# A change to a kernel

A Trainium2 kernel in Tile. Each change is traced through the code before it is run; then its result is given, and at the end why.

## The reference

~~~python
import math
import jax, jax.numpy as jnp
from jax import lax
import numpy as np
D_MODEL = 1024
BATCH = 1
SEQ = 4096
DEPTH = 1
N_META = 16
D_MIX = D_MODEL
HEAD_DIM = 64
D_FOX = D_MIX // 2
D_RWKV = D_MIX - D_FOX
H_FOX = D_FOX // HEAD_DIM
H_RWKV = D_RWKV // HEAD_DIM
RANK_W = 64
RANK_A = 64
Q_BLOCK = 128
NORM_EPS = 1e-6
GN_EPS = 64e-5
NEG_INF = -1e30
FOX_SIZES = (D_FOX, D_FOX, D_FOX, H_FOX, D_FOX)
RWKV_SIZES = (D_RWKV, D_RWKV, D_RWKV, RANK_W, RANK_A, D_RWKV)
D_FOX_IN = sum(FOX_SIZES)
D_RWKV_IN = sum(RWKV_SIZES)
D_IN = D_FOX_IN + D_RWKV_IN
D_SHIFT = 3 * D_RWKV + RANK_W + RANK_A
kernel_name = "hymba_fox_rwkv7_hybrid_block"
def _split(p, sizes):
    offs = [int(o) for o in np.cumsum(sizes)[:-1]]
    return jnp.split(p, offs, axis=-1)
def rmsnorm(x, w):
    xf = x.astype(jnp.float32)
    y = xf * lax.rsqrt(jnp.mean(xf * xf, axis=-1, keepdims=True) + NORM_EPS)
    return (y * w.astype(jnp.float32)).astype(x.dtype)
def _heads(t, n_heads):
    b, l, _ = t.shape
    return t.reshape(b, l, n_heads, -1).transpose(0, 2, 1, 3)
def _fox_block(q, k, v, cq, ck, q_start):
    qb, kb = q.shape[2], k.shape[2]
    s = jnp.einsum('bhqd,bhkd->bhqk', q, k).astype(jnp.float32) / math.sqrt(HEAD_DIM)
    s = s + cq[..., :, None] - ck[..., None, :]
    q_pos = q_start + jnp.arange(qb)
    k_pos = jnp.arange(kb)
    s = jnp.where(k_pos[None, :] <= q_pos[:, None], s, NEG_INF)
    p = jax.nn.softmax(s, axis=-1)
    return jnp.einsum('bhqk,bhkd->bhqd', p, v.astype(jnp.float32))
def fox_branch(p, b_f):
    b, l, _ = p.shape
    q, k, v, fl, z = _split(p, FOX_SIZES)
    q, k, v = _heads(q, H_FOX), _heads(k, H_FOX), _heads(v, H_FOX)
    log_f = jax.nn.log_sigmoid(fl.astype(jnp.float32) + b_f.astype(jnp.float32))
    c = jnp.cumsum(log_f, axis=1).transpose(0, 2, 1)
    n_real = l - N_META
    bounds = [(0, N_META)] + [(N_META + i * Q_BLOCK, min(N_META + (i + 1) * Q_BLOCK, l))
                              for i in range(-(-n_real // Q_BLOCK))]
    outs = [_fox_block(q[:, :, s0:s1], k[:, :, :s1], v[:, :, :s1], c[:, :, s0:s1], c[:, :, :s1], s0)
            for (s0, s1) in bounds]
    o = jnp.concatenate(outs, axis=2).transpose(0, 2, 1, 3).reshape(b, l, D_FOX)
    return (o * jax.nn.silu(z.astype(jnp.float32))).astype(p.dtype)
def _rwkv7_step(S, inp):
    r_t, w_t, k_t, v_t, a_t, b_t = inp
    sa = jnp.einsum('bhij,bhj->bhi', S, a_t)
    S = S * w_t[:, :, None, :] + sa[..., None] * b_t[:, :, None, :] + v_t[..., None] * k_t[:, :, None, :]
    y = jnp.einsum('bhij,bhj->bhi', S, r_t)
    return S, y
def rwkv_branch(p, mu, w0, w_up, a0, a_up, k_k, k_a, r_k, gn_w, gn_b):
    b, l, _ = p.shape
    f32 = jnp.float32
    ps, z = p[..., :D_SHIFT], p[..., D_SHIFT:]
    prev = jnp.pad(ps, ((0, 0), (1, 0), (0, 0)))[:, :-1]
    ps = (ps + mu * (prev - ps)).astype(f32)
    r, k, v, wd, ad = _split(ps, (D_RWKV, D_RWKV, D_RWKV, RANK_W, RANK_A))
    w = -jax.nn.softplus(-(w0.astype(f32) + jnp.tanh(wd) @ w_up.astype(f32))) - 0.5
    decay = jnp.exp(-jnp.exp(w))
    a = jax.nn.sigmoid(a0.astype(f32) + ad @ a_up.astype(f32))
    kk = (k * k_k.astype(f32)).reshape(b, l, H_RWKV, HEAD_DIM)
    kk = kk * lax.rsqrt(jnp.sum(kk * kk, axis=-1, keepdims=True) + 1e-12)
    k = k * (1.0 + (a - 1.0) * k_a.astype(f32))
    hd = lambda t: t.reshape(b, l, H_RWKV, HEAD_DIM)
    r, k, v, decay, a = hd(r), hd(k), hd(v), hd(decay), hd(a)
    a_vec, b_vec = -kk, kk * a
    tm = lambda t: jnp.moveaxis(t, 1, 0)
    S0 = jnp.zeros((b, H_RWKV, HEAD_DIM, HEAD_DIM), f32)
    _, y = lax.scan(_rwkv7_step, S0, (tm(r), tm(decay), tm(k), tm(v), tm(a_vec), tm(b_vec)))
    y = jnp.moveaxis(y, 0, 1)
    mean = jnp.mean(y, axis=-1, keepdims=True)
    var = jnp.mean(jnp.square(y - mean), axis=-1, keepdims=True)
    y = ((y - mean) * lax.rsqrt(var + GN_EPS)).reshape(b, l, D_RWKV)
    y = y * gn_w.astype(f32) + gn_b.astype(f32)
    bonus = jnp.sum(r * k * r_k.astype(f32), axis=-1, keepdims=True) * v
    y = y + bonus.reshape(b, l, D_RWKV)
    return (y * jax.nn.silu(z.astype(f32))).astype(p.dtype)
def setup_inputs(seed: int = 0) -> dict:
    key = jax.random.key(seed)
    ks = jax.random.split(key, 20)
    nrm = jax.random.normal
    x = nrm(ks[0], (BATCH, SEQ, D_MODEL), jnp.float32)
    meta = nrm(ks[1], (N_META, D_MODEL), jnp.float32)
    norm_w = 1.0 + 0.1 * nrm(ks[2], (DEPTH, D_MODEL), jnp.float32)
    w_in = nrm(ks[3], (DEPTH, D_MODEL, D_IN), jnp.float32) * D_MODEL ** -0.5
    b_f = jax.random.uniform(ks[4], (DEPTH, H_FOX), jnp.float32, 1.0, 5.0)
    mu_shift = jax.random.uniform(ks[5], (DEPTH, D_SHIFT), jnp.float32)
    w0 = jax.random.uniform(ks[6], (DEPTH, D_RWKV), jnp.float32, -7.0, -1.0)
    w_up = 0.5 * nrm(ks[7], (DEPTH, RANK_W, D_RWKV), jnp.float32) * RANK_W ** -0.5
    a0 = 0.5 * nrm(ks[8], (DEPTH, D_RWKV), jnp.float32)
    a_up = 0.5 * nrm(ks[9], (DEPTH, RANK_A, D_RWKV), jnp.float32) * RANK_A ** -0.5
    k_k = 0.85 + 0.05 * nrm(ks[10], (DEPTH, D_RWKV), jnp.float32)
    k_a = 1.0 + 0.05 * nrm(ks[11], (DEPTH, D_RWKV), jnp.float32)
    r_k = 0.1 * nrm(ks[12], (DEPTH, H_RWKV, HEAD_DIM), jnp.float32)
    gn_w = 1.0 + 0.1 * nrm(ks[13], (DEPTH, D_RWKV), jnp.float32)
    gn_b = 0.02 * nrm(ks[14], (DEPTH, D_RWKV), jnp.float32)
    w_out = nrm(ks[15], (DEPTH, D_MIX, D_MODEL), jnp.float32) * D_MIX ** -0.5
    final_norm_w = 1.0 + 0.1 * nrm(ks[16], (D_MODEL,), jnp.float32)
    return {"x": x, "meta": meta, "norm_w": norm_w, "w_in": w_in, "b_f": b_f,
            "mu_shift": mu_shift, "w0": w0, "w_up": w_up, "a0": a0, "a_up": a_up,
            "k_k": k_k, "k_a": k_a, "r_k": r_k, "gn_w": gn_w, "gn_b": gn_b,
            "w_out": w_out, "final_norm_w": final_norm_w}
def reference(x, meta, norm_w, w_in, b_f, mu_shift, w0, w_up, a0, a_up, k_k, k_a, r_k,
              gn_w, gn_b, w_out, final_norm_w):
    b = x.shape[0]
    h = jnp.concatenate([jnp.broadcast_to(meta[None].astype(x.dtype), (b, N_META, x.shape[-1])), x], axis=1)
    for l in range(DEPTH):
        u = rmsnorm(h, norm_w[l])
        p = u @ w_in[l]
        p_fox, p_rwkv = p[..., :D_FOX_IN], p[..., D_FOX_IN:]
        y_fox = fox_branch(p_fox, b_f[l])
        y_rwkv = rwkv_branch(p_rwkv, mu_shift[l], w0[l], w_up[l], a0[l], a_up[l],
                             k_k[l], k_a[l], r_k[l], gn_w[l], gn_b[l])
        h = h + jnp.concatenate([y_fox, y_rwkv], axis=-1) @ w_out[l]
    h = rmsnorm(h, final_norm_w)
    return h[:, N_META:]
_drawn_inputs = setup_inputs
def setup_inputs(seed=0):
    import zlib
    import numpy as np
    out = dict(_drawn_inputs(seed))
    spreads = {}
    factors = {'w_up': 7.347, 'gn_b': 7.808}
    for name, (base, spread) in spreads.items():
        noise = np.random.default_rng([zlib.crc32(name.encode()), seed]).standard_normal(out[name].shape)
        drawn = base * np.exp(spread * noise) if base else spread * noise
        out[name] = __import__('jax').numpy.asarray(drawn.astype(out[name].dtype))
    for name, factor in factors.items():
        out[name] = (out[name] * factor).astype(out[name].dtype)
    return out
~~~

## The kernel

This version passes the check below. Parts that the changes do not touch are left out, as marked.

~~~python
import math
from contextlib import ExitStack
import concourse.bass as bass
import concourse.tile as tile
from concourse import mybir
from concourse._compat import with_exitstack
F32 = mybir.dt.float32
F32R = mybir.dt.float32r
F16 = mybir.dt.float16
BF16 = mybir.dt.bfloat16
AF = mybir.ActivationFunctionType
ALU = mybir.AluOpType
PSUM = bass.MemoryType.PSUM
DRAM = bass.MemoryType.DRAM
P = 128
# ... lines 16 to 18 left out
HD = 64
NB = 256
C = 32
# ... lines 22 to 28 left out
NRG = 13
U_SCALE = 2.0 ** 10
W_SCALE = 2.0 ** 15
UNSCALE = 1.0 / (U_SCALE * W_SCALE)
QK_SCALE = 2.0 ** 10
PR = (300000, 290000, 295000, 100000, 3000, 97000, 100000, 3000)
NREST = 26
SEG = 1024
CH = 1024
NHL, NSP = 6, 9
HEADS = (4, 5, 0, 1, 2, 3, 6, 7)
POOL_SHARE = 60
# ... lines 41 to 46 stand in the diff
P_SHIFT = 15 * math.log(2.0)
class Ordered:
    def __init__(self, tc, eng):
        self.tc, self.eng, self.mode, self.last = tc, eng, None, None
        self.info = mybir.DependencyInfo(mybir.DependencyClass.NoSync, mybir.DependencyReason.DATA)
    def __getattr__(self, name):
        f = getattr(self.eng, name)
        if self.mode is None or name in ("dma_start", "dma_start_transpose"):
            return f
        def call(*args, **kw):
            r = f(*args, **kw)
            if self.mode == "note":
                self.last = r.ins
            elif self.last is not None:
                self.tc.add_manual_dep(r.ins, self.last.name, self.info, reason="order")
            return r
        return call
@with_exitstack
def hymba_kernel(ctx: ExitStack, tc, x, meta, norm_w, w_in, b_f, mu_shift, w0, w_up, a0, a_up,
                 k_k, k_a, r_k, gn_w, gn_b, w_out, final_norm_w, out, stop_after=None):
    nc = tc.nc
    SEQ = x.shape[0]
    T = SEQ + N_META
    NFULL = SEQ // NB
    NT = SEQ // P
    TP = SEQ + P
    G, SP = nc.gpsimd, nc.sync
# ... lines 74 to 81 stand in the diff
            mm(o, l, r, k == 0, k == 23)
            if k % QM == QM - 1 and (n == NB or k == 23):
                yield QM * n / NB * (1 if n == NB else 24 / QM) / 48
    def bc(ap, shape):
        return ap.to_broadcast(shape)
    const = ctx.enter_context(tc.tile_pool(name="const", bufs=1, side="left"))
    dram = ctx.enter_context(tc.tile_pool(name="dram", bufs=1, space=DRAM))
    NBLK = NFULL + 1
    u_d = [dram.tile([P, 2, KT, NB], F16, name=f"u_d{b}") for b in range(NBLK)]
    yr_d = dram.tile([4, P, TP], F32, name="yr_d")
    ident = const.tile([P, P], F32, name="ident")
    G.memset(ident, 1.0)
    G.affine_select(out=ident, in_=ident, pattern=[[-1, P]], compare_op=ALU.is_equal, fill=0.0,
                    base=0, channel_multiplier=1)
    tri = const.tile([P, P], F32, name="tri")
    G.memset(tri, 1.0)
    G.affine_select(out=tri, in_=tri, pattern=[[1, P]], compare_op=ALU.is_ge, fill=0.0,
                    base=0, channel_multiplier=-1)
# ... lines 100 to 111 left out
    A.activation(epsv[:, 0:1], half[:, 0:1], AF.Exp)
# ... lines 113 to 115 left out
    def prep_weights(pools, ranges, WU, n_out, nb_out=None, width=P):
# ... lines 117 to 119 left out
        for (c0, ncol) in ranges:
            if pieces and sum(m for (_, m) in pieces[-1][1]) + ncol <= width:
# ... lines 122 to 125 left out
        def load(off, cols):
            n = sum(m for (_, m) in cols)
# ... lines 128 to 134 left out
            A.activation(WU[:, 1, :, off:off + n].bitcast(BF16), wst[:, :, :n], AF.Square)
            return wst
        for (off, cols) in pieces:
            wst = load(off, cols)
            yield 1
            n = sum(m for (_, m) in cols)
# ... lines 141 to 144 left out
            for g in range(ng):
                m = min(P, n - g * P)
                for kt in range(KT):
                    mm(pss[:m, g:g + 1], sq[:, kt, g * P:g * P + m], onesb[:, 0:1], kt == 0, kt == KT - 1)
# ... lines 149 to 152 left out
            for g in range(ng):
                m = min(P, n - g * P)
                V.tensor_scalar(out=ss[:m, g:g + 1], in0=pss[:m, g:g + 1], scalar1=1e-30, scalar2=None,
                                op0=ALU.add)
# ... lines 157 to 161 left out
            for g in range(ng):
                m = min(P, n - g * P)
                mm(psb[:, 0, g * P:g * P + m], bc(sc[:, g:g + 1], [P, P]), ident[:, :m])
                if nb_out is not None:
                    mm(psb[:, 1, g * P:g * P + m], bc(n_out[:, g0 + g:g0 + g + 1], [P, P]), ident[:, :m])
# ... lines 167 to 169 left out
            if nb_out is not None:
                V.tensor_copy(nb_out[:, off:off + n], psb[:, 1, :n])
            A.activation(WU[:, 0, :, off:off + n], wst[:, :, :n], AF.Copy)
# ... lines 173 to 200 left out
    wp1 = ls.enter_context(tc.tile_pool(name="wp1", bufs=4, side="left"))
# ... lines 202 to 204 left out
    with ExitStack() as rs:
        def rpool(name, bufs, **kw):
            return rs.enter_context(tc.tile_pool(name=name, bufs=bufs, side="right", **kw))
# ... lines 208 to 212 left out
        ps_chz = rpool("ps_chz", 2, space=PSUM)
# ... lines 214 to 218 left out
        with ExitStack() as st0:
# ... lines 220 to 222 left out
            def load_x(bi):
                b, t0, n = blocks[bi]
                xts[bi] = []
                for s in range(-(-n // P)):
# ... lines 227 to 230 left out
                    for (o, k, src) in h_rows(t0 + s * P, m):
                        (A if bi < 2 else SP).dma_start(xt[o:o + k, :], src)
                    xts[bi].append(xt)
            def make_u(bi):
                b, t0, n = blocks[bi]
                if 0 < bi < NBLK - 1:
                    load_x(bi + 1)
                u = (fi if bi < 2 else xp).tile([P, 2, KT, NB], F16, tag="u", name="u")
                for s, xt in enumerate(xts.pop(bi)):
# ... lines 240 to 242 left out
                    A.activation(xs[:, 1, :], xt, AF.Square, scale=2.0 ** -5, accum_out=ss)
                    V.tensor_scalar(out=ss, in0=ss, scalar1=NORM_EPS, scalar2=U_SCALE ** -2,
                                    op0=ALU.add, op1=ALU.mult)
                    G.tensor_tensor(out=rst, in0=ss, in1=half[:, 0:1], op=ALU.pow)
                    A.activation(xs[:, 0, :], xt, AF.Copy, scale=rst)
# ... lines 248 to 259 left out
            def prep_R(j, q=A):
                n = min(256, NRG * P - j * 256)
                wR.append(wunit(wp1 if j < 3 else wp2))
                g = slice(2 * j, 2 * j + n // P)
                c0 = COL_R + 256 * j
                pools = (wprep, (ps_mm, "mm"), V if j == 0 else G, 2, lambda: q)
                ranges, width = ([(c0, P), (c0 + P, P)], P) if j == 0 else ([(c0, n)], 256)
                for _ in prep_weights(pools, ranges, wR[j], nR[:, g], width=width):
# ... lines 268 to 286 left out
            kkT = pvec(k_k[0], "kkT")
            kaT = pvec(k_a[0], "kaT")
            rkT = pvec(r_k[0].rearrange("h d -> (h d)"), "rkT")
# ... lines 290 to 293 left out
            ka1 = wr.tile([P, 4], F32, name="ka1")
            ka2 = wr.tile([P, 4], F32, name="ka2")
            G.tensor_scalar(out=ka1, in0=kaT, scalar1=0.5, scalar2=None, op0=ALU.mult)
            G.tensor_scalar(out=ka2, in0=kaT, scalar1=-0.5, scalar2=1.0, op0=ALU.mult, op1=ALU.add)
# ... lines 298 to 310 left out
            for hp in range(2):
                q0 = 64 * hp
# ... lines 313 to 318 left out
            xinit = wr.tile([P, 8, C], BF16, name="xinit")
            G.memset(xinit, 1.0)
            for q in range(4):
                G.affine_select(out=xinit[32 * q:32 * q + 32], in_=xinit[32 * q:32 * q + 32],
                                pattern=[[-1, 8], [1, C]], compare_op=ALU.is_equal, fill=0.0,
# ... lines 324 to 331 left out
            for _ in prep_weights((wprep, (ps_mm, "mm"), G, 2, lambda: A), [(COL_FL, 8)], WF, nfl, nflb, width=256):
# ... lines 333 to 338 left out
            for bi in range(3, NBLK):
                make_u(bi)
        fq = SP
        big = rpool("big", 3)
        tmpp = rpool("tmpp", 1)
        S = tmpp.tile([P, 4, HD], F32, tag="S", name="S0", bufs=3)
        V.memset(S, 0.0)
        def load_u(bi):
            b, t0, n = blocks[bi]
# ... lines 348 to 352 left out
            fq.dma_start(u, u_d[b])
            return u
        u_tail = fi.tile([P, 2, KT, C], F16, name="u_tail", bufs=1)
        SP.dma_start(u_tail, u_d[NFULL][:, :, :, :C])
        phases = [[0, 1]] + [[b] for b in range(2, NFULL - 2)] + [[NFULL - 2, NFULL - 1, NFULL]]
        cars = [None] * 7
        width = [NB if n == NB else C for (_, _, n) in blocks]
        def in_proj(bi, u, j):
            t0, n = blocks[bi][1], width[bi]
            m = 1 if j == 6 else 2
            g = slice(2 * j, 2 * j + m)
            ps = ps_in.tile([P, 2, NB], F32, tag="in", name="ps_in")
            prt = fi.tile([P, 2, NB], F32, tag="prt", name="prt")
            for i in range(m):
                yield from acc(ps[:, i, :n], [(wR[j][:, w, kt, i * P:(i + 1) * P], u[:, h, kt, :n])
                                              for kt in range(KT) for (w, h) in PARTS])
            for i in range(m):
                A.activation(prt[:, i, :n], ps[:, i, :n], AF.Copy, scale=s1[:, 2 * j + i:2 * j + i + 1])
                V.scalar_tensor_tensor(out=prt[:, i, 1:n], in0=ps[:, i, 0:n - 1],
                                       scalar=s2[:, 2 * j + i:2 * j + i + 1],
                                       in1=prt[:, i, 1:n], op0=ALU.mult, op1=ALU.add)
            if cars[j] is not None:
                V.tensor_tensor(out=prt[:, :m, 0], in0=prt[:, :m, 0], in1=cars[j][:, :m], op=ALU.add)
            if n == NB:
                cars[j] = prj.tile([P, 2], F32, tag=f"car{j}", name="car")
                V.tensor_tensor(out=cars[j][:, :m], in0=ps[:, :m, n - 1], in1=s2[:, g], op=ALU.mult)
            SP.dma_start(p_d[g, :, t0:t0 + n].rearrange("g p t -> p g t"), prt[:, :m, :n])
        wpools = (f1, (ps_in, "in"), V, 1, lambda: fq)
        def qk_weights(p, w, pool):
            wqk, n = wunit(pool), f1.tile([P, 2], F32, tag="n", name="fn")
            yield from prep_weights(wpools, [(COL_Q + p * P, P), (COL_K + p * P, P)], wqk, n)
            g = f1.tile([P, 1], F32, tag="g", name="fg")
            V.tensor_tensor(out=g, in0=n[:, 0:1], in1=n[:, 1:2], op=ALU.mult)
            V.tensor_scalar(out=g, in0=g, scalar1=HD ** -0.5, scalar2=None, op0=ALU.mult)
            psg = ps_in.tile([P, 4], F32, tag="in", name="psg")
            mm(psg[:, 0:1], blk, g)
            mm(psg[:, 1:3], bc(g, [P, P]), blk2h)
            gs = f1.tile([P, 4], F32, tag="gs", name="gs")
            V.tensor_scalar(out=gs[:, 0:3], in0=psg[:, 0:3], scalar1=1e-8, scalar2=None, op0=ALU.max)
            sq = fi.tile([P, 1], F32, tag="sqs", name="sqs", bufs=4)
            V.reciprocal(sq, gs[:, 0:1])
            V.tensor_tensor(out=sq, in0=sq, in1=g, op=ALU.mult)
            V.tensor_scalar(out=sq, in0=sq, scalar1=UNSCALE * QK_SCALE, scalar2=None, op0=ALU.mult)
            sc, isc = scs[:, p, 0], scs[:, p, 1]
            V.tensor_scalar(out=sc, in0=gs[:, 1:3], scalar1=QK_SCALE ** -2, scalar2=None, op0=ALU.mult)
            V.reciprocal(isc, sc)
            V.tensor_scalar(out=isc, in0=isc, scalar1=-1.0, scalar2=None, op0=ALU.mult)
            w.update(wqk=wqk, sq=sq)
        def vz_weights(p, w, pool):
            wvz, n = wunit(pool), f1.tile([P, 2], F32, tag="n", name="fn")
            nb = fi.tile([P, 2 * P], F32, tag="nb", name="fnb", bufs=3)
            yield from prep_weights(wpools, [(COL_V + p * P, P), (COL_ZF + p * P, P)], wvz, n, nb)
            V.tensor_scalar(out=nb[:, 0:P], in0=nb[:, 0:P], scalar1=0.5 / QK_SCALE, scalar2=None, op0=ALU.mult)
            V.tensor_scalar(out=nb[:, P:], in0=nb[:, P:], scalar1=UNSCALE, scalar2=None, op0=ALU.mult)
            w.update(wvz=wvz, nb=nb)
        def qk_block(p, w, bi, u):
            b, t0, n = blocks[bi]
# ... lines 410 to 415 left out
            for j in range(2):
                s = w["sq"] if j == 0 else UNSCALE * QK_SCALE
                A.activation(qk[:, 3 * j, :n], ps[:, j, :n], AF.Copy, scale=s)
# ... lines 419 to 421 left out
            fq.dma_start(qk_d[p][:, :, t0:t0 + n].rearrange("a p t -> p a t"), qk[:, :, :n])
        def vz_block(p, w, bi, u):
            b, t0, n = blocks[bi]
# ... lines 425 to 431 left out
            vt = fi.tile([P, 2, 2, 2, HD], F16, tag="vt", name="vt")
            pv = ps[:m, :ns, 0:P].rearrange("p s (h d) -> p s h d", d=HD)
            A.activation(vt[:m, :ns, :, 0, :], pv, AF.Copy, scale=UNSCALE * QK_SCALE)
# ... lines 435 to 437 left out
            fq.dma_start(v_d[p][t0:t0 + n].rearrange("(s t) e -> t s e", t=m),
# ... lines 439 to 443 left out
            A.activation(th[:m, :ns], zt[:m, :ns], AF.Tanh, scale=0.5)
            V.scalar_tensor_tensor(out=zt[:m, :ns], in0=th[:m, :ns], scalar=1.0, in1=zt[:m, :ns],
                                   op0=ALU.add, op1=ALU.mult)
            V.tensor_tensor(out=zt[:m, :ns], in0=zt[:m, :ns], in1=bc(nb[:m, 0:P].unsqueeze(1), [m, ns, P]),
                            op=ALU.mult)
            fq.dma_start(zf_d[p][t0:t0 + n].rearrange("(s t) e -> t s e", t=m), zt[:m, :ns])
        def fl_block(bi, u):
            b, t0, n = blocks[bi]
# ... lines 452 to 462 left out
        def gate_weights(j, w, pool):
            w["wz"] = wunit(pool)
            yield from prep_weights(wpools, [(COL_ZR + 256 * j, P), (COL_ZR + 256 * j + P, P)], w["wz"],
                                    zn[:, 2 * j:2 * j + 2])
            V.tensor_scalar(out=zn[:, 2 * j:2 * j + 2], in0=zn[:, 2 * j:2 * j + 2], scalar1=0.5 * UNSCALE,
                            scalar2=None, op0=ALU.mult)
        def gate_block(w, j, bi, u):
            b, t0, n = blocks[bi]
# ... lines 471 to 476 left out
            for g in range(2):
                A.activation(zt[:, g, :n], ps[:, g, :n], AF.Copy, scale=zn[:, 2 * j + g:2 * j + g + 1])
                A.activation(th[:, g, :n], ps[:, g, :n], AF.Tanh, scale=zn[:, 2 * j + g:2 * j + g + 1])
            V.scalar_tensor_tensor(out=zt[:, :, :n], in0=th[:, :, :n], scalar=1.0, in1=zt[:, :, :n],
                                   op0=ALU.add, op1=ALU.mult)
            fq.dma_start(zr_d[2 * j:2 * j + 2, :, t0:t0 + n].rearrange("g p t -> p g t"), zt[:, :, :n])
        def forget():
# ... lines 484 to 487 left out
            V.tensor_tensor(out=lf, in0=lf, in1=bc(bfb.unsqueeze(1), [P, NJ, 8]), op=ALU.add)
            V.scalar_tensor_tensor(out=e, in0=xx, scalar=-1.0, in1=xx, op0=ALU.mult, op1=ALU.max)
            A.activation(e, e, AF.Exp, scale=-1.0)
            acc = e
            V.tensor_scalar(out=s, in0=e, scalar1=2.0, scalar2=None, op0=ALU.add)
# ... lines 493 to 495 left out
            V.tensor_scalar(out=acc, in0=s2_, scalar1=2.0 / 15, scalar2=2.0 / 13, op0=ALU.mult, op1=ALU.add)
            for dd in (11, 9, 7, 5, 3, 1):
                V.tensor_tensor(out=acc, in0=acc, in1=s2_, op=ALU.mult)
                V.tensor_scalar(out=acc, in0=acc, scalar1=2.0 / dd, scalar2=None, op0=ALU.add)
# ... lines 500 to 504 left out
            for j0 in range(0, NJ, 2):
                k = min(2, NJ - j0)
                psc = ps_in.tile([8, 2, P], F32, tag="in", name="fpsc")
                for j in range(k):
                    mm(psc[:, j], lf[:, j0 + j], tri)
                row = t1k()[:8]
                for j in range(k):
                    V.tensor_scalar(out=row[:, j * P:(j + 1) * P], in0=psc[:, j],
                                    scalar1=last[:, 0:1] if j == 0 else row[:, j * P - 1:j * P],
                                    scalar2=None, op0=ALU.add)
                last = f1.tile([8, 2], F32, tag="rowl", name="rowl")
                V.tensor_copy(last[:, 0:1], row[:, k * P - 1:k * P])
                SP.dma_start(c_d[:, j0 * P:(j0 + k) * P], row[:, :k * P])
                yield 0.1
        wd = [{} for _ in range(6)]
# ... lines 520 to 566 stand in the diff
            for i in range(4):
                yield from run_pass(i)
        fill = projections()
        with tc.high_priority(offset=PR[7]):
            while done[0] < LEAD:
                next(fill)
        def rwkv_pre(st):
            pr, ns, t0 = st["pr"], st["ns"], st["t0"]
            nch = ns // C
            nq = 4 * nch
            sl = slice(0, ns)
            Rr, Kk, Vv = pr[:, 0:4, sl], pr[:, 4:8, sl], pr[:, 8:12, sl]
            v4 = lambda ap: ap.rearrange("p g (c t) -> p g c t", t=C)
            v3 = lambda ap: ap.rearrange("p g (c t) -> p (g c) t", t=C)
            B4 = lambda t4: bc(t4.unsqueeze(2), [P, 4, ns])
            tw = tmpp.tile([65, P], F32, tag="tw", name="tw")
            V.memset(tw[64:65, :], 1.0)
            A.activation(tw[0:64, :ns], pr[0:64, 12, sl], AF.Tanh)
            psw = ps_mm.tile([P, 512], F32, tag="mm", name="psw")
            mm(psw[:ns], tw[:, :ns], wup)
            yield
            thw = tmpp.tile([P, 512], F32, tag="t1", name="thw")
            A.activation(thw[:ns], psw[:ns], AF.Tanh, scale=0.5)
            V.tensor_scalar(out=thw[:ns], in0=thw[:ns], scalar1=1.0, scalar2=None, op0=ALU.add)
            psc = ps_mm.tile([P, 4, P], F32, tag="mm", name="psc")
            for g in range(4):
                mm(psc[:, g, :ns], thw[:ns, g * P:(g + 1) * P], mtri[:ns, :ns])
            yield
            Pt = tmpp.tile([P, 4, 4, C + 1], F32, tag="Pt", name="Pt")
            Pt = Pt[:, :, :nch, :]
            G.memset(Pt[:, :, :, 0:1], 1.0)
            A.activation(Pt[:, :, :, 1:C + 1], v4(psc[:, :, :ns]), AF.Exp)
            PC = big.tile([P, 4, nch], F32, tag="PC", name="PC")
            V.tensor_copy(PC, Pt[:, :, :, C])
            iP = tmpp.tile([P, 4, ns], F32, tag="iP", name="iP")
            A.activation(iP, psc[:, :, :ns], AF.Exp, scale=-1.0)
            psa = ps_mm.tile([P, 4, P], F32, tag="mm", name="psa")
            for g in range(4):
                mm(psa[:, g, :ns], aup[64:128, g * P:(g + 1) * P], pr[64:128, 12, sl])
            yield
            tha = tmpp.tile([P, 4, ns], F32, tag="tha", name="tha")
# ... lines 608 to 614 stand in the diff
            mm(psk[:, :, :ns], blk, t1)
            yield
            A.activation(t1, psk[:, :, :ns], AF.Copy, scale=2.0, bias=2e-12)
            V.reciprocal(t1, t1)
            AR = big.tile([P, 4, 4, 2, C], F32, tag="AR", name="AR")[:, :, :nch]
            BK = tmpp.tile([P, 4, 4, 2, C], F32, tag="BK", name="BK")[:, :, :nch]
            V.scalar_tensor_tensor(out=AR[:, :, :, 0, :], in0=v4(kk0), scalar=-1.0, in1=Pt[:, :, :, 0:C],
                                   op0=ALU.mult, op1=ALU.mult)
            yield
            V.scalar_tensor_tensor(out=kk0, in0=tha, scalar=1.0, in1=kk0, op0=ALU.add, op1=ALU.mult)
            V.tensor_tensor(out=t1, in0=t1, in1=kk0, op=ALU.mult)
# ... lines 626 to 633 stand in the diff
            V.tensor_tensor(out=AR[:, :, :, 1, :], in0=v4(Rr), in1=Pt[:, :, :, 1:C + 1], op=ALU.mult)
            yield
            SC = big.tile([P, 4, 4, 2 * C], F32, tag="SC", name="SC")
            AB = tmpp.tile([P, 4, 4, C], F32, tag="t1", name="AB")
            for c0 in range(0, nch, 2):
                w = min(2, nch - c0)
                psx = ps_sx.tile([P, 2, 4, 64], F32, tag="sx", name="psx")
                for ci in range(w):
                    for g in range(4):
                        for hp in range(2):
                            q = slice(64 * hp, 64 * hp + 64)
                            mm(psx[q, ci, g], BK[q, g, c0 + ci].rearrange("p a t -> p (a t)"),
                               AR[q, g, c0 + ci].rearrange("p a t -> p (a t)"))
                    yield
                V.tensor_tensor(out=SC[:, c0:c0 + w].rearrange("p c g t -> p (c g) t"),
                                in0=psx[:, :w].rearrange("p c g t -> p (c g) t"),
                                in1=bc(mask.unsqueeze(1), [P, 4 * w, 64]), op=ALU.mult)
                for hp in range(2):
                    q = slice(64 * hp + 32, 64 * hp + 64)
                    A.activation(AB[q, c0:c0 + w].rearrange("p c g t -> p (c g) t"),
                                 psx[q, :w, :, 0:C].rearrange("p c g t -> p (c g) t"), AF.Copy)
                yield
            nh = 8 * nch
            a_d = dram.tile([nh, C, C], F32, name="a_d", tag="a_d", bufs=3)
            x_d = dram.tile([nh, C, C], F32, name="x_d", tag="x_d", bufs=3)
            for hp in range(2):
                SP.dma_start(a_d[hp * nq:(hp + 1) * nq].rearrange("q s t -> s q t"),
                             AB[64 * hp + 32:64 * hp + 64, :nch].rearrange("p c g t -> p (c g) t"))
            Am = tmpp.tile([P, C * C], F32, tag="Am", name="Am")
# ... lines 663 to 666 left out
            X = tmpp.tile([P, 8, C], F32, tag="X", name="X", bufs=2)
            tm = tmpp.tile([P, 8, C], F32, tag="tm", name="tm")
            G.tensor_copy(X, xinit)
            for s in range(C - 1):
                k = C - 1 - s
                G.tensor_tensor(out=tm[:, :, :k], in0=bc(X[:, :, s:s + 1], [P, 8, k]),
                                in1=bc(Am[:, s * C + s + 1:s * C + C].unsqueeze(1), [P, 8, k]), op=ALU.mult)
                G.tensor_tensor(out=X[:, :, s + 1:], in0=X[:, :, s + 1:], in1=tm[:, :, :k], op=ALU.add)
            for r in range(4):
                SP.dma_start(x_d[:, 8 * r:8 * r + 8, :], X[32 * r:32 * r + nh])
            XT = big.tile([P, 4, 4, C], F32, tag="XT", name="XT")
            for hp in range(2):
                SP.dma_start(XT[64 * hp:64 * hp + 32, :nch].rearrange("p c g t -> p (c g) t"),
                             x_d[hp * nq:(hp + 1) * nq].rearrange("q s t -> s q t"))
            st.update(nch=nch, PC=PC, AR=AR, SC=SC, XT=XT, BK=BK, tha=tha)
            yield
        def rwkv_pre2(st):
            ns, nch, PC, BK, tha, pr = (st[k] for k in ("ns", "nch", "PC", "BK", "tha", "pr"))
            nq = 4 * nch
            Rr, Vv = pr[:, 0:4, :ns], pr[:, 8:12, :ns]
            B4 = lambda t4: bc(t4.unsqueeze(2), [P, 4, ns])
            psv = ps_mm.tile([P, 4, P], F32, tag="mm", name="psv")
            for g in range(4):
                PE.transpose(psv[:ns, g], Vv[:, g], ident)
            VT = tmpp.tile([P, 2, 4, HD], F32, tag="iP", name="VT")
            A.activation(VT[:ns].rearrange("p a g d -> p g a d"),
                         psv[:ns].rearrange("p g (a d) -> p g a d", d=HD), AF.Copy)
            UV = big.tile([P, 4, 4, HD], F32, tag="UV", name="UV", bufs=2)
            v_dr = dram.tile([P, 2, 4 * HD], F32, name="v_dr", tag="v_dr", bufs=3)
            SP.dma_start(v_dr[:ns], VT[:ns].rearrange("p a g d -> p a (g d)"))
            for hp in range(2):
# ... lines 698 to 704 stand in the diff
            yield
            BT = big.tile([P, 4, 4, HD], F32, tag="BT", name="BT", bufs=2)
            for c0 in range(0, nch, 2):
                w = min(2, nch - c0)
                pst = ps_sx.tile([P, 4, 2, HD], F32, tag="sx", name="pst")
                for g in range(4):
                    PE.transpose(pst[:64 * w, g].rearrange("p a d -> p (a d)"),
                                 BK[:, g, c0:c0 + w].rearrange("p c a t -> p (c a t)"), ident)
                for ci in range(w):
# ... lines 714 to 721 stand in the diff
            bon = big.tile([P, 4, ns], F32, tag="bon", name="bon", bufs=3)
            V.tensor_tensor(out=bon, in0=psbo[:, :, :ns], in1=Vv, op=ALU.mult)
            st.update(BT=BT, UV=UV, bon=bon)
            yield
        def rwkv_chain(st):
            nonlocal S
            XT, BT, UV, PC, SC, AR = (st[k] for k in ("XT", "BT", "UV", "PC", "SC", "AR"))
            st["Y"] = Y = tmpp.tile([P, 4, 2, HD], F32, tag="Y", name="Y", bufs=2)
# ... lines 730 to 745 stand in the diff
                    for hp in range(2):
                        z = slice(64 * hp, 64 * hp + 32)
                        mm(psu[64 * hp + 32:64 * hp + 64, g], XT[z, c, g], Z[z, g])
                A.activation(UV[32:64, c], psu[32:64], AF.Copy)
                V.tensor_copy(UV[96:128, c], psu[96:128])
                yield
                pso = ps_ch.tile([P, 4, HD], F32, tag="ch", name="pso")
                for g in range(4):
                    for hp in range(2):
                        q = slice(64 * hp, 64 * hp + 64)
                        mm(pso[q, g], BT[q, c, g], UV[q, c, g])
                Sn = tmpp.tile([P, 4, HD], F32, tag="S", name="S", bufs=3)
                V.tensor_tensor(out=Sn, in0=pso, in1=spc, op=ALU.add)
                S = Sn
# ... lines 760 to 770 stand in the diff
            Y8 = Y.rearrange("p g a d -> p (g a) d")[:ns]
            Yf = Y.rearrange("p g a d -> p (g a d)")
            B8 = lambda t: bc(t[:ns].unsqueeze(2), [ns, 8, HD])
            mu = tmpp.tile([P, 8], F32, tag="gmu", name="gmu")
            va = tmpp.tile([P, 8], F32, tag="gva", name="gva")
            V.tensor_reduce(out=mu[:ns], in_=Y8, axis=mybir.AxisListType.X, op=ALU.add)
            V.tensor_scalar(out=mu[:ns], in0=mu[:ns], scalar1=1.0 / HD, scalar2=None, op0=ALU.mult)
            V.tensor_tensor(out=Y8, in0=Y8, in1=B8(mu), op=ALU.subtract)
            yield
            sq = tmpp.tile([P, 8, HD], F32, tag="kk0", name="sqd")
            A.activation(sq[:ns], Y8, AF.Square)
            V.tensor_reduce(out=va[:ns], in_=sq[:ns], axis=mybir.AxisListType.X, op=ALU.add)
            V.tensor_scalar(out=va[:ns], in0=va[:ns], scalar1=1.0 / HD, scalar2=GN_EPS, op0=ALU.mult, op1=ALU.add)
# ... lines 784 to 786 left out
            psd = ps_mm.tile([P, 4, P], F32, tag="mm", name="psd")
            for g in range(4):
                PE.transpose(psd[:, g, :ns], Yf[:ns, g * P:(g + 1) * P], ident[:ns, :ns])
            yield
            Yt = tmpp.tile([P, 4, ns], F32, tag="kk0", name="Yt")
            for g in range(4):
                A.activation(Yt[:, g], psd[:, g, :ns], AF.Identity, scale=gwT[:, g:g + 1], bias=gbT[:, g:g + 1])
            V.tensor_tensor(out=Yt, in0=Yt, in1=bon, op=ALU.add)
# ... lines 795 to 797 left out
        subs = [(o, P) for o in range(0, SEQ, P)] + [(SEQ, C)]
        sts = {}
        def load_p(k):
            if k < len(subs):
                while done[0] <= k * P // NB:
                    next(fill)
# ... lines 804 to 817 left out
        for k in range(-2, len(subs)):
            rest = beside(k)
            if k < 0:
                with tc.high_priority(offset=PR[1]):
                    for _ in rest:
# ... lines 823 to 826 left out
            for hop in range(hops):
                order("note")
                with tc.high_priority(offset=PR[0]):
                    next(chain)
                order("behind")
                with tc.high_priority(offset=PR[1]):
                    for _ in range(-(-NREST // 12) if hop < hops - 1 else 99):
                        if next(rest, 0) == 0:
                            break
                credit += RATE
                with tc.high_priority(offset=PR[6]):
                    while credit > 0:
                        credit -= next(fill, 99)
        order(None)
        while done[0] < NBLK:
            next(fill)
        for _ in rwkv_post(sts.pop(len(subs) - 1)):
            pass
    if stop_after == "R":
        with tc.tile_pool(name="dbg", bufs=2) as dbg:
# ... lines 847 to 853 left out
    with ExitStack() as fs:
        def apool(name, bufs, **kw):
            return fs.enter_context(tc.tile_pool(name=name, bufs=bufs, side="right", **kw))
        DQ = A
# ... lines 858 to 862 left out
        at = apool("at", 2)
# ... lines 864 to 867 left out
        G.affine_select(out=dmask, in_=dmask, pattern=[[-1, P]], compare_op=ALU.is_ge, fill=-1e30,
                        base=0, channel_multiplier=1)
        def projected(p, t):
            while done[PASS_OF[p]] * NB < min(t, SEQ + 1):
                next(late)
        def head_load(h, c):
            p, hp = divmod(h, 2)
            q0 = 64 * hp
# ... lines 876 to 883 left out
            V.tensor_scalar(out=cb[:, :n], in0=cb[:, :n], scalar1=scs[:, p, 1, hp:hp + 1], scalar2=None,
                            op0=ALU.mult)
            Vt = kv.tile([P, CH // P + 1, P], F16, tag="V", name="Vt")
            DQ.dma_start(Vt[:, :CH // P], v_d[p][ta:ta + CH, hp * P:hp * P + P].rearrange("(j t) e -> t j e", t=P))
            if n > CH:
                DQ.dma_start(Vt[:N_META, CH // P], v_d[p][SEQ:T, hp * P:hp * P + P])
# ... lines 890 to 895 left out
        def attention(h, i, head, dst):
            nonlocal nseg
            p, hp = divmod(h, 2)
            q0 = 64 * hp
            if i % 4 == 0:
# ... lines 901 to 907 left out
                Zt = at.tile([P, 4, HD], F32, tag="Z", name="Zt")
# ... lines 909 to 916 left out
            for a0 in range(0, W, SEG):
                sp = at.tile([P, SEG], F32, tag="sp", name="sp", bufs=NSP)
                sps.append(sp)
                for a in range(a0, min(a0 + SEG, W), 1024):
# ... lines 921 to 924 left out
                    for a2 in range(a, b, 512):
                        b2 = min(a2 + 512, b)
                        dg = max(a2, min(b2, W - P))
                        for v in range(2):
                            mm(ps[:, a2 - a:b2 - a], Q[:, v, qs], head[c][0][:, a2 - o:b2 - o], v == 0, v == 1 and dg == b2)
                        if dg < b2:
                            mm(ps[:, dg - a:b2 - a], identb, dmask[:, dg - W + P:b2 - W + P], False, True)
                    V.tensor_tensor_reduce(out=sp[:, a - a0:b - a0], in0=ps[:, :b - a], in1=head[c][2][:, a - o:b - o],
                                           scale=scs[:, p, 0, hp:hp + 1],
                                           scalar=(-3e38 if ni == 0 else mt[:, ni - 1:ni]),
                                           op0=ALU.add, op1=ALU.max, accum_out=mt[:, ni:ni + 1])
                    ni += 1
            nm = at.tile([P, 8], F32, tag="nm", name="nm", bufs=8)
            V.tensor_scalar(out=nm[:, 0:1], in0=mt[:, ni - 1:ni], scalar1=-1.0, scalar2=P_SHIFT,
                            op0=ALU.mult, op1=ALU.add)
            yield
            hts = []
            for a in range(0, W, SEG):
# ... lines 943 to 945 left out
                A.activation(sp[:, :n], sp[:, :n], AF.Exp, bias=nm[:, 0:1], accum_out=nm[:, 1 + a // SEG:2 + a // SEG])
# ... lines 947 to 951 left out
                A.activation(hl3[:, 0, :n], sp[:, :n], AF.Copy)
# ... lines 953 to 962 left out
            for a, ht in zip(range(0, W, SEG), hts):
# ... lines 964 to 966 left out
                for j in range(nt):
# ... lines 968 to 972 left out
                    mm(pso, ht[:k, j], Vj[:k], first, False)
                    mm(pso[:, 0:HD], ht[:k, nt + j], Vj[:k, 0:HD], False, last)
            ns = len(sps)
            if ns > 1:
                V.tensor_reduce(out=nm[:, 1:2], in_=nm[:, 1:1 + ns], axis=mybir.AxisListType.X, op=ALU.add)
            V.reciprocal(nm[:, 7:8], nm[:, 1:2])
            o1 = at.tile([P, HD], F32, tag="o1", name="o1", bufs=4)
            A.activation(o1, pso[:, HD:], AF.Copy)
            V.tensor_tensor(out=o1, in0=pso[:, 0:HD], in1=o1, op=ALU.add)
# ... lines 982 to 991 left out
        def out_weights(ow, k0):
            OH = ow.tile([P, 4, D], F32R, name="OH")
            OL = ow.tile([P, 4, D], F32R, name="OL")
            for k in range(4):
                wt = at.tile([P, SEG], F32, tag="sp", name="wt", bufs=NSP)[:, :D]
                DQ.dma_start(wt, w_out[0, (k0 + k) * P:(k0 + k + 1) * P, :])
                A.activation(OH[:, k], wt, AF.Copy)
                V.tensor_tensor(out=OL[:, k], in0=wt, in1=OH[:, k].bitcast(F32), op=ALU.subtract)
            return OH, OL
        def split(op, y):
            yH = op.tile([P, 4, P], F32R, tag="yH", name="yH")
            yL = op.tile([P, 4, P], F32R, tag="yL", name="yL")
            A.activation(yH, y, AF.Copy)
            V.tensor_tensor(out=yL, in0=y, in1=yH.bitcast(F32), op=ALU.subtract)
            return yH, yL
        def out_proj(OW, ys, xt):
            yH, yL = ys
            for c in range(2):
# ... lines 1010 to 1012 left out
                for kt in range(4):
                    for (yy, ww) in ((yH, 0), (yH, 1), (yL, 0)):
                        mm(psp, yy[:, kt], OW[ww][:, kt, cs], k == 0, k == 11)
                        k += 1
                V.tensor_tensor(out=xt[:, cs], in0=psp, in1=xt[:, cs], op=ALU.add)
# ... lines 1018 to 1030 left out
        def filler():
            yield from fill
            ls.close()
            with ExitStack() as os_:
# ... lines 1035 to 1037 left out
                for _ in rwkv_out(op, OW):
                    yield 0.5
        left = sum(max(0, NFULL - done[i]) * n for i, n in ((1, 2), (2, 4), (3, 4))) + 0.5 * NT
# ... lines 1041 to 1043 left out
        before = None
        def finish():
            nonlocal before
            if before is not None:
                h, i, gen, yo = before
                next(gen)
                if HEADS.index(h) == 7:
                    DQ.dma_start(yf_d[i * P:(i + 1) * P, h * HD:h * HD + HD], yo[:, i % 4])
                elif i % 4 == 3:
                    DQ.dma_start(yf_d[(i - 3) * P:(i + 1) * P, h * HD:(h + 1) * HD]
                                 .rearrange("(s t) e -> t s e", t=P), yo)
            before = None
        def advance(hx, i):
            nonlocal before, yo
            h = HEADS[hx]
            fetch(hx, i)
            if i % 4 == 0:
                yo = at.tile([P, 4, HD], F32, tag="yo", name="yo")
            gen = attention(h, i, heads[h], yo[:, i % 4])
            next(gen)
            finish()
            next(gen)
            before = h, i, gen, yo
        yo = None
        for hx in range(7):
            for i in range(NT):
# ... lines 1070 to 1072 left out
                with tc.high_priority(offset=PR[5]):
                    while spent * 7 * NT * (NT + 3) < work * 2 * total:
                        cost = next(late, None)
                        if cost is None:
                            break
                        spent += cost
        for _ in late:
# ... lines 1080 to 1086 left out
        def out_prep(i):
# ... lines 1088 to 1092 left out
            for g in range(4):
                PE.transpose(pst[:, g], yf[:, g * P:(g + 1) * P], ident)
            return split(op, pst), xt
        def out_rows(i, ys, xt):
# ... lines 1097 to 1099 left out
            A.activation(sq, xt, AF.Square, scale=2.0 ** -5, accum_out=ss[:, 0:1])
            V.tensor_scalar(out=ss[:, 0:1], in0=ss[:, 0:1], scalar1=NORM_EPS, scalar2=None, op0=ALU.add)
# ... lines 1102 to 1105 left out
        for i in range(NT):
            with tc.high_priority(offset=PR[4]):
                advance(7, i)
            if i > 0:
                nxt = out_prep(i - 1)
                if ready is not None:
                    out_rows(i - 2, *ready)
                ready = nxt
        finish()
        nxt = out_prep(NT - 1)
        out_rows(NT - 2, *ready)
        out_rows(NT - 1, *nxt)
# ... lines 1118 to 1139 left out
~~~

## The check

Each version is built for the chip and then run in the instruction-level simulator with its race detector on. The run must end, and the outputs must be finite and agree with the reference within bounds. A version can fail by a data race, a semaphore race, a deadlock, NaN or inf, wrong values, a read of memory that it has not written, or a refusal by the build. The simulator fills memory that was never written with NaN and refuses most reads of bytes that still belong to an earlier tile. Tile gives a tile its slot at its first write; tiles of one tag take their slots in the order in which the code first writes them, while other ready work may be reordered; a deadlock over slots is found when the kernel is built.

## Change 1, to the kernel above

~~~diff
--- before.py
+++ after.py
@@ -41,6 +41,7 @@
 FILL = 1.0
 PASS_OF = (2, 2, 1, 3)
 QM = 12
+PSTEP = 1
 RATE = 0.4
 LEAD = 4
 PARTS = ((0, 0), (0, 1), (1, 0))
@@ -74,8 +75,8 @@
     V, A, PE = (Ordered(tc, e) for e in (nc.vector, nc.scalar, nc.tensor))
     def order(mode):
         V.mode = A.mode = PE.mode = mode
-    def mm(o, l, r, start=True, stop=True):
-        PE.matmul(o, lhsT=l, rhs=r, start=start, stop=stop)
+    def mm(o, l, r, start=True, stop=True, **kw):
+        PE.matmul(o, lhsT=l, rhs=r, start=start, stop=stop, **kw)
     def acc(o, pairs):
         n = o.shape[-1]
         for k, (l, r) in enumerate(pairs):
@@ -520,47 +521,41 @@
         unit = lambda f, *a: lambda bi, u: f(*a, bi, u)
         pair_units = lambda p: [unit(qk_block, p, wd[p]), unit(vz_block, p, wd[p])]
         passes = [
-            ([unit(lambda j, bi, u: in_proj(bi, u, j), j) for j in range(7)] + [fl_block],
-             [(-1, qk_weights(2, wd[2], wp1)), (0, vz_weights(2, wd[2], wp1)),
-              (1, qk_weights(0, wd[0], wp1)), (2, vz_weights(0, wd[0], wp1))]),
-            (pair_units(2), [(0, qk_weights(1, wd[1], wp1)), (1, vz_weights(1, wd[1], wp1))]),
-            (pair_units(0) + pair_units(1),
-             [(0, qk_weights(3, wd[3], wp1)), (1, vz_weights(3, wd[3], wp1)),
-              (2, gate_weights(0, wd[4], wp1)), (3, gate_weights(1, wd[5], wp1))]),
-            (pair_units(3) + [unit(gate_block, wd[4 + j], j) for j in range(2)], [])]
-        prep = []
-        def step(done):
-            while prep:
-                if prep[0][0] >= done:
-                    return
-                if next(prep[0][1], None) is not None:
-                    return
+            [unit(lambda j, bi, u: in_proj(bi, u, j), j) for j in range(7)] + [fl_block],
+            pair_units(2),
+            pair_units(0) + pair_units(1),
+            pair_units(3) + [unit(gate_block, wd[4 + j], j) for j in range(2)]]
+        prep = [((1, 0), (-1, 0), qk_weights(2, wd[2], wp1)), ((1, 1), (0, 0), vz_weights(2, wd[2], wp1)),
+                ((2, 0), (0, 1), qk_weights(0, wd[0], wp1)), ((2, 1), (0, 2), vz_weights(0, wd[0], wp1)),
+                ((2, 2), (1, 0), qk_weights(1, wd[1], wp1)), ((2, 3), (1, 1), vz_weights(1, wd[1], wp1)),
+                ((3, 0), (2, 0), qk_weights(3, wd[3], wp1)), ((3, 1), (2, 1), vz_weights(3, wd[3], wp1)),
+                ((3, 2), (2, 2), gate_weights(0, wd[4], wp1)), ((3, 3), (2, 3), gate_weights(1, wd[5], wp1))]
+        ended = (-1, 0)
+        done = [0] * 4
+        def step():
+            while prep and prep[0][1] <= ended:
+                if next(prep[0][2], None) is not None:
+                    return True
                 prep.pop(0)
-        done = [0] * 4
+            return False
         def run_pass(i):
-            nonlocal prep, fq
+            nonlocal ended, fq
             if i >= 2:
                 fq = G
-            units, nxt = passes[i]
-            while prep:
-                step(99)
-                yield 0.05
-            prep = list(nxt)
             for ip, ph in enumerate(phases):
                 us = [load_u(bi) for bi in ph]
-                for j, f in enumerate(units):
+                for j, f in enumerate(passes[i]):
+                    while prep and prep[0][0] <= (i, j):
+                        if step():
+                            yield 0.05
                     for bi, u in zip(ph, us):
                         yield from f(bi, u)
-                        if ip == len(phases) - 1:
-                            step(j)
-                            step(j)
-                        elif ip >= 4:
-                            step(0)
+                        if i > 0 or ip >= 4:
+                            for _ in range(PSTEP):
+                                step()
+                    if ip == len(phases) - 1:
+                        ended = (i, j)
                 done[i] += len(ph)
-            if i < 2:
-                while prep:
-                    step(99)
-                    yield 0.05
             if i == 0:
                 yield from forget()
         def projections():
@@ -608,7 +603,8 @@
             for g in range(4):
                 A.activation(tha[:, g], psa[:, g, :ns], AF.Tanh, scale=0.5, bias=a0T[:, g:g + 1])
             kk0 = tmpp.tile([P, 4, ns], F32, tag="kk0", name="kk0")
-            V.tensor_tensor(out=kk0, in0=Kk, in1=B4(kkT), op=ALU.mult)
+            for g in range(4):
+                A.activation(kk0[:, g], Kk[:, g], AF.Copy, scale=kkT[:, g:g + 1])
             t1 = tmpp.tile([P, 4, ns], F32, tag="t1", name="t1")
             A.activation(t1, kk0, AF.Square)
             psk = ps_mm.tile([P, 4, P], F32, tag="mm", name="psk")
@@ -626,8 +622,7 @@
             yield
             V.tensor_tensor(out=BK[:, :, :, 1, :], in0=v4(t1), in1=v4(iP), op=ALU.mult)
             for g in range(4):
-                V.tensor_scalar(out=tha[:, g], in0=tha[:, g], scalar1=ka1[:, g:g + 1],
-                                scalar2=ka2[:, g:g + 1], op0=ALU.mult, op1=ALU.add)
+                A.activation(tha[:, g], tha[:, g], AF.Identity, scale=ka1[:, g:g + 1], bias=ka2[:, g:g + 1])
             yield
             V.tensor_tensor(out=tha, in0=tha, in1=Kk, op=ALU.mult)
             V.tensor_tensor(out=BK[:, :, :, 0, :], in0=v4(tha), in1=v4(iP), op=ALU.mult)
@@ -698,7 +693,7 @@
                 SP.dma_start(UV[64 * hp:64 * hp + 32, :nch].rearrange("p c g d -> p c (g d)"),
                              v_dr[:ns, hp].rearrange("(c t) e -> t c e", t=C))
             yield
-            V.tensor_tensor(out=BK.rearrange("p g c a t -> p (g c) (a t)"),
+            G.tensor_tensor(out=BK.rearrange("p g c a t -> p (g c) (a t)"),
                             in0=BK.rearrange("p g c a t -> p (g c) (a t)"),
                             in1=bc(PC.rearrange("p g c -> p (g c)").unsqueeze(2), [P, nq, 2 * C]),
                             op=ALU.mult)
@@ -714,8 +709,9 @@
                     for hp in range(2):
                         A.activation(BT[64 * hp:64 * hp + 64, c0 + ci], pst[64 * ci:64 * ci + 64, :, hp], AF.Copy)
                 yield
+            for g in range(4):
+                A.activation(tha[:, g], tha[:, g], AF.Copy, scale=rkT[:, g:g + 1])
             V.tensor_tensor(out=tha, in0=tha, in1=Rr, op=ALU.mult)
-            V.tensor_tensor(out=tha, in0=tha, in1=B4(rkT), op=ALU.mult)
             yield
             psbo = ps_mm.tile([P, 4, P], F32, tag="mm", name="psbo")
             mm(psbo[:, :, :ns], blk, tha)
@@ -730,16 +726,16 @@
             for c in range(st["nch"]):
                 spc = tmpp.tile([P, 4, HD], F32, tag="spc", name="spc")
                 V.tensor_tensor(out=spc, in0=S, in1=bc(PC[:, :, c:c + 1], [P, 4, HD]), op=ALU.mult)
-                psz = ps_chz.tile([P, 2, 4, HD], F32, tag="chz", name="psz")
+                psz = ps_chz.tile([P, 4, HD], F32, tag="chz", name="psz")
                 for g in range(4):
                     for hp in range(2):
                         q = slice(64 * hp, 64 * hp + 64)
                         z = slice(64 * hp, 64 * hp + 32)
-                        mm(psz[q, 0, g], SC[z, c, g], UV[z, c, g], True, False)
-                        mm(psz[q, 0, g], AR[q, g, c].rearrange("p a t -> p (a t)"), S[q, g], False, True)
+                        mm(psz[q, g], SC[z, c, g], UV[z, c, g], True, False)
+                        mm(psz[q, g], AR[q, g, c].rearrange("p a t -> p (a t)"), S[q, g], False, True)
                 Z = tmpp.tile([P, 4, HD], F32, tag="Z", name="Z", bufs=2)
-                A.activation(Z[0:64], psz[0:64, 0], AF.Copy)
-                V.tensor_copy(Z[64:128], psz[64:128, 0])
+                A.activation(Z[0:32], psz[0:32], AF.Copy)
+                V.tensor_copy(Z[64:96], psz[64:96])
                 yield
                 psu = ps_ch.tile([P, 4, HD], F32, tag="ch", name="psu")
                 for g in range(4):
@@ -760,11 +756,11 @@
                 for g in range(4):
                     for hp in range(2):
                         u = slice(64 * hp + 32, 64 * hp + 64)
-                        mm(psz[u, 1, g], SC[u, c, g, C:], UV[u, c, g])
+                        mm(psz[u, g], SC[u, c, g, C:], UV[u, c, g], False, True, skip_group_check=True)
                 t = slice(C * c, C * c + C)
                 for hp in range(2):
                     u = slice(64 * hp + 32, 64 * hp + 64)
-                    V.tensor_tensor(out=Y[t, :, hp], in0=psz[u, 1], in1=Z[u], op=ALU.add)
+                    A.activation(Y[t, :, hp], psz[u], AF.Copy)
                 yield
         def rwkv_post(st):
             ns, t0, Y, bon = st["ns"], st["t0"], st["Y"], st["bon"]
~~~

### Trace

1. The diff, hunk by hunk.
 - `PSTEP = 1` is a new constant.
 - `mm` forwards `**kw` to `PE.matmul`.
 - The weight-preparation schedule changes: per-pass lists become one `prep` list of (deadline, readiness, generator), gated by `ended`. It touches the `wp1` slots (bufs=4), the `f1` tiles and PSUM tag "in".
 - `kk0`: one V multiply becomes four ACT copies with `scale=kkT[:, g:g + 1]`.
 - `tha`: four V tensor_scalars become ACT Identity with `ka1` and `ka2`.
 - The BK scaling moves from V to G.
 - The `rkT` multiply becomes ACT copies ahead of the multiply by `Rr`.
 - `psz` shrinks from [P,2,4,HD] to [P,4,HD], one bank; `Z` keeps only rows 0:32 and 64:96.
 - The third matmul now adds into `psz[u, g]` with start False, and Y becomes an ACT copy of `psz[u]`.

2. Schedule: does the readiness gate protect the `wp1` slots? `wR[0..2]` take three and `qk_weights(2)` the fourth. If each `wunit` takes one slot, as the gates suggest (`wunit` is left out), the next writers are vz2 (over `wR[0]`, gate (0,0)), qk0 (over `wR[1]`, gate (0,1)), vz0 (over `wR[2]`, gate (0,2)), qk1 (over qk2, gate (1,0)), vz1 (over vz2, gate (1,1)), qk3 (gate (2,0)), vz3 (gate (2,1)), and the two gates (gates (2,2), (2,3)). `ended = (i, j)` is set only when `ip == len(phases) - 1` and all blocks of unit j have been emitted. Each new writer is therefore emitted after the last reader of the slot it replaces.

3. Can `while prep and prep[0][0] <= (i, j)` spin with `step()` returning False? That needs a due entry whose gate exceeds `ended`. At (1,0) the gate is (-1,0). At (2,0) it is (0,1), with `ended` at (1,1). At (2,2) it is (1,0). At (3,0)..(3,3) the gates go up to (2,3), with `ended` at (2,3). All satisfied, so no endless Python loop arises.

4. Are `wd` entries filled before use? `w.update(...)` runs after the last yield, and `step` pops only on exhaustion. Because the loop runs until no entry is due, `w["sq"]` and `w["nb"]` exist before their units. `nonlocal ended, fq` names variables bound in the outer function, and `done` is bound before `run_pass`.

5. Could a half-finished generator be alive when `forget()` uses `f1`? SEQ=4096 gives NFULL=16 and 14 phases, the last with 3 blocks. In that phase, units 1..7 give 21 steps for vz2, qk0 and vz0; qk1 then stays gated at (1,0). The visible yields are one per piece, two pieces each, so at least 6 steps are needed. Some lines of `prep_weights` and the tags of `forget` are left out; on the printed lines the three generators finish before `forget`.

6. New operands on ACT. `AF.Copy` with a per-partition scale is the form already used in `A.activation(xs[:, 0, :], xt, AF.Copy, scale=rst)`, and Identity with scale and bias is the form used in `rwkv_post`. `kkT`, `rkT`, `ka1` and `ka2` are set up before the chunk loop. `tha[:, g]` in place has the same shape on both sides. Multiplying by rk before `Rr` gives the same product up to rounding.

7. BK on G. Operands are BK (tag "BK" of `tmpp`) and PC (tag "PC" of `big`), both SBUF, so the Trainium skill's bar on GpSimd touching PSUM is not met. The following PE transposes read BK through a dependency that Tile tracks, so moving the engine does not lose a wait.

8. Z's narrower copies. Readers are `XT[z, c, g], Z[z, g]` with z = 0:32 and 64:96, exactly the rows written. The removed Y add was the only reader of rows 32:64 and 96:128. No uninitialised read follows.

9. The accumulating `psz`: do the written bits survive until the third matmul? Trace c=0, hp=0, q=0:64, quadrants 0 and 1; the tile sits in one bank with g at columns 64g..64g+63.
 - g=0: `mm(psz[q, g], SC..., True, False)` clears the bank's bits over quadrants 0 and 1, then writes columns 0:64 and sets their bits. The AR matmul with start False adds correctly.
 - g=1: another start True. By the Trainium skill's PSUM page, the start flag clears bits over the whole 2 KiB bank for the written quadrants, not just the output's columns. Bits of columns 0:64 become clear while the data stay. Columns 64:128 are set and accumulated.
 - g=2 does the same to columns 64:128, and g=3 to columns 128:192.
 - At the end only columns 192:256 have bits set. hp=1 gives the identical picture in quadrants 2 and 3.

10. Next, Z copies rows 0:32 and 64:96; data are intact, so Z, `psu`, UV and the state update are right. ACT and V accesses change no bits. The `pso` and `psu` tiles are other live tiles in other banks, so they set none here either.

11. Then `mm(psz[u, g], SC[u, c, g, C:], UV[u, c, g], False, True, skip_group_check=True)` with u=32:64 (quadrant 1). For g=0, 1, 2 the bits are clear, so the result overwrites the SC·UV and AR·S partial sum. For g=3 the bits are set and it adds. Does g=0's own write help g=1? It sets only columns 0:64. `skip_group_check=True` appears to silence a check on groups and cannot restore bits.

12. `A.activation(Y[t, :, hp], psz[u], AF.Copy)` then takes g=0..2 without the readout of the incoming state and the V rows' term. The old code carried that part in `Z[u]` and added it; the add is gone. This repeats for every c in every chunk. For the first chunk S is zero, but the SC·UV term over V is lost at once. Six of eight heads are affected, and group normalisation cannot rebuild the missing term.

13. Ordering of the bank: PE writes `psz[u]` after ACT and V read other rows of it. Tile serialises pairs of engines on one bank within a tensor, so no collision appears.

14. Ranking. The schedule, ACT and G moves close on printed lines, with some `f1` details unseen. The bit loss is independent of scheduling, since PE issues the starts g=0..3 in order ahead of the third matmuls. Overwritten partials are finite, and the simulator follows written bits, so the forecast is a run that ends with a wrong `y_rwkv` and an output outside the bounds.

Verdict before the run: it gives wrong values (chance of passing: 10 in 100).

### Result

The version gave wrong values.

~~~text
output 0 (1, 4096, 1024): relative error 5.389e-01 (under 2e-2 is asked for); farthest at (0, 758, 489): -1.5783727169036865 for 1.8145495653152466
~~~

## Trying a fix

Steps 9 to 12 found this fault; relative error 5.389e-01 against 2e-2 is its forecast `y_rwkv` damage. A repair can keep all four column ranges' bits set until the third matmul: clear only at g=0, in both quadrant pairs. No other printed group resumes after a sibling's start.

~~~diff
--- before.py
+++ after.py
@@ -732,6 +732,7 @@
                         q = slice(64 * hp, 64 * hp + 64)
                         z = slice(64 * hp, 64 * hp + 32)
-                        mm(psz[q, g], SC[z, c, g], UV[z, c, g], True, False)
-                        mm(psz[q, g], AR[q, g, c].rearrange("p a t -> p (a t)"), S[q, g], False, True)
+                        mm(psz[q, g], SC[z, c, g], UV[z, c, g], g == 0, False, skip_group_check=g > 0)
+                        mm(psz[q, g], AR[q, g, c].rearrange("p a t -> p (a t)"), S[q, g], False, True,
+                           skip_group_check=g > 0)
                 Z = tmpp.tile([P, 4, HD], F32, tag="Z", name="Z", bufs=2)
                 A.activation(Z[0:32], psz[0:32], AF.Copy)
~~~

The g=0 matmul of each `hp` clears its two quadrants. The SC matmuls for g=1 to 3 find clear bits, overwrite and set them; AR adds, and the third matmul adds again for every head. Slots and banks are unchanged. The risk is the bookkeeping for groups without their own start, for which the keyword already used on the third matmul is passed. A fault in the unseen schedule lines could still appear, but looks less likely. Chance of passing: 85 in 100.

The patched version passed the check.

The run confirms the cure within the check; the patched version was not run on a chip. The patch cures the fault by changing flags alone, adds no wait and gives up no part of the change. It does not show whether the two new uses of `skip_group_check` are needed, since no run left them out. No other printed place needs the same repair.

## Why change 1 failed

The rule is on the Trainium skill's PSUM page: a start matmul clears the written bits of the whole 2 KiB bank in the quadrants it writes. Before the change, each pair for a `g` finished before the next start, and the third product went to `psz[u, 1]` with its own start, while `Z[u]` carried the partial. The page measures this on trn2 with no error raised, so a chip would give wrong numbers too (not run).

The trace in hindsight. The forecast was right. Step 9 decided it, by following the bits through the four starts; steps 11 and 12 carried that to the output. Step 2 rested on the left-out `wunit`, and step 5 on left-out lines of `prep_weights` and `forget`. Step 11's remark that `skip_group_check=True` "appears to silence a check" was a guess. The patched version keeps the new schedule, the ACT scalings, the BK multiply on G and the narrower Z, and passes. That settles the doubts over steps 2 and 5 for the check; what `skip_group_check=True` does stays unshown.

To carry over. When a later matmul is made to accumulate into a PSUM tile whose column groups share a bank and quadrants, list every start matmul issued there before it and check that none comes after the group's own partial sum was written.
